# A change to a kernel

A Trainium2 kernel in raw Bass. Each change is traced through the code before it is run; then its result is given, and at the end why.

## The inputs

From the reference program:

~~~python
D_MODEL = 1024
BATCH = 1
SEQ = 1024
DEPTH = 1
D_MIX = D_MODEL
D_A = D_MIX // 2
D_B = D_MIX - D_A
CHUNK = 128
H_A = 4
HD_A = D_A // H_A
H_B = 4
HD_B = D_B // H_B
CONV_W = 31
D_FF = 4 * D_MODEL
IN_COLS = 2 * D_A + 2 * D_B
EPS = 1e-6
DEPTH_2 = 2
N_A_LAYERS = DEPTH_2 // 2
N_B_LAYERS = DEPTH_2 - N_A_LAYERS
QB = 128
DA_HEAD_DIM = 64
DA_HEADS = D_MODEL // (2 * DA_HEAD_DIM)
DA_QK = DA_HEADS * 2 * DA_HEAD_DIM
DA_V = DA_HEADS * 2 * DA_HEAD_DIM
DA_IN = 2 * DA_QK + DA_V + DA_V
LAMBDA_INIT = tuple(0.8 - 0.6 * math.exp(-0.3 * l) for l in range(N_A_LAYERS))
SB_HEAD_DIM = 64
SB_HEADS = D_MODEL // SB_HEAD_DIM
SB_W = SB_HEADS * SB_HEAD_DIM
SB_IN = SB_W + SB_W
ROPE_THETA = 500000.0
ROT_DIM = DA_HEAD_DIM // 4
RMS_EPS = 1e-6
_drawn_inputs = setup_inputs
def setup_inputs(seed=0):
    out = dict(first_inputs(seed))
    for name, value in second_inputs(seed + 1).items():
        if name != "x":
            out[name + "_2"] = value
    return out
def setup_inputs(seed=0):
    import zlib
    import numpy as np
    out = dict(_drawn_inputs(seed))
    spreads = {}
    factors = {'sgu_ln_g': 3.856,
     'sgu_ln_b': 8.0,
     'conv_ln_b': 4.939,
     'a_norm_2': 4.021,
     'a_q_norm_2': 8.0,
     'a_k_norm_2': 8.0,
     'a_lq1_2': 7.542,
     'a_lk1_2': 5.4,
     'a_lk2_2': 4.772,
     'a_subln_2': 6.245,
     'kv_norm_2': 7.005,
     'b_norm_2': 7.102}
    for name, (base, spread) in spreads.items():
        noise = np.random.default_rng([zlib.crc32(name.encode()), seed]).standard_normal(out[name].shape)
        drawn = base * np.exp(spread * noise) if base else spread * noise
        out[name] = __import__('jax').numpy.asarray(drawn.astype(out[name].dtype))
    for name, factor in factors.items():
        out[name] = (out[name] * factor).astype(out[name].dtype)
    return out
~~~

## The kernel

This version passes the check below. Parts that the changes do not touch are left out, as marked.

~~~python
import math
from contextlib import ExitStack
import concourse.bass as bass
from concourse import mybir
F32 = mybir.dt.float32
F16 = mybir.dt.float16
BF16 = mybir.dt.bfloat16
I32 = mybir.dt.int32
ALU = mybir.AluOpType
ACT = mybir.ActivationFunctionType
AX = mybir.AxisListType
P = 128
S = 1024
D = 1024
NT = S // P
# ... lines 16 to 31 left out
    def up(self, *key, by=1):
        self.n += by
        self.value[key] = self.n
        return self.sem, by
    def at(self, *key):
        return self.sem, self.value.get(key, 1)
    def last(self):
        return self.sem, self.n
class Nothing:
    def then_inc(self, sem, by):
        return self
class Program:
    def __init__(self, engine=None):
        self.engine, self.passed = engine, {}
    def wait_ge(self, sem, value):
        if sem and self.passed.get(sem.name, 0) < value:
            self.passed[sem.name] = value
            if self.engine:
                self.engine.wait_ge(sem, value)
# ... lines 51 to 62 left out
    def tensor_copy(self, *a):
        return self.engine.tensor_copy(*a) if self.engine else Nothing()
    def tensor_tensor(self, *a):
        return self.engine.tensor_tensor(*a) if self.engine else Nothing()
    def tensor_scalar(self, *a):
        return self.engine.tensor_scalar(*a) if self.engine else Nothing()
    def scalar_tensor_tensor(self, out, in0, scalar, in1, op0, op1):
        if not self.engine:
            return Nothing()
        return self.engine.scalar_tensor_tensor(out=out, in0=in0, scalar=scalar, in1=in1, op0=op0, op1=op1)
# ... lines 73 to 78 left out
    def reciprocal(self, *a):
        return self.engine.reciprocal(*a) if self.engine else Nothing()
# ... lines 81 to 89 left out
        self.turn, self.place, self.held, self.before, self.emptied = 0, {}, {}, {}, {}
# ... lines 91 to 101 left out
    def ap(self, key):
        return self.aps[self.place.get(key, 0)]
    def empty(self, keys, signal, *mark):
        up = signal.up(*mark)
        for key in keys:
            self.emptied[key] = signal.last()
        return up
# ... lines 109 to 138 left out
def block_kernel(nc, A):
    ctx = ExitStack()
    with ctx:
# ... lines 142 to 144 left out
        def sig(name):
            if name not in signals:
                signals[name] = Signal(ctx.enter_context(nc.semaphore("s_" + name)))
            return signals[name]
# ... lines 149 to 153 left out
        WS = RG[:, 8192:16384]
        ident = sb("ident", [P, P])
        ones = sb("ones", [P, P])
        OV = sb("OV", [P, 2304])
# ... lines 158 to 172 left out
        lamt = sb("lamt", [P, 8])
# ... lines 174 to 180 left out
        oss = sb("oss", [P, 16])
# ... lines 182 to 184 left out
        banks = Banks(PS)
# ... lines 186 to 190 left out
        def col(i, n=1):
            return scl[:, i:i + n]
# ... lines 193 to 279 left out
        AT = [OV[:, 0:1024], WS[:, 7168:8192]]
        def ea(u):
            return RG[:, 512 * u:512 * u + 512] if u < 4 else EA[u % 4]
        def e2(u):
            return RG[:, 2048 + 512 * u:2560 + 512 * u] if u < 3 else E2[u % 3]
        X3 = view_kt(R3)
        K2 = R1[:, :].bitcast(F16).rearrange("p (s k n) -> p s k n", s=2, k=8)
        V2 = view_kt(R2)
        Q2 = R3[:, 0:8192].bitcast(F16).rearrange("p (s k n) -> p s k n", s=2, k=8)
        EB = [WS[:, 1024 * i:1024 * i + 1024] for i in range(4)]
        EC = [WS[:, 4096 + 1024 * i:5120 + 1024 * i] for i in range(3)]
        AT2 = [OV[:, 1024 * i:1024 * i + 1024] for i in range(2)]
        def kept(u):
            return EB[2 + u] if u < 2 else EC[u % 3]
        XB3 = view_kt(R1)
        OUT = [R3[:, 1024 * i:1024 * i + 1024] for i in range(8)]
        turned_taps = 16
        taps_order = ([(0, w) for w in range(1, 11)]
                      + [(m, w) for w in range(1, TAPS - 10) for m, w in ((0, w + 10), (1, w))]
                      + [(m, w) for w in range(1, 11) for m, w in ((1, w + 20), (2, w))]
                      + [(2, w) for w in range(11, TAPS)] + [(3, w) for w in range(turned_taps + 1, TAPS)])
        ao_order = [(c, n, mi) for c in range(2) for n in range(2) for mi in range(4)]
        out_order = [(n, c, mi) for n in range(2) for c in range(2) for mi in range(4)]
        half_first = [(mi, n) for n in range(2) for mi in range(4)]
        tile_first = [(mi, n) for mi in range(4) for n in range(2)]
        q_units = [(c, t) for c in range(2) for t in range(4)] + [(c, t) for c in range(2) for t in range(4, 8)]
        qk_units = [(0, c, t) for c, t in q_units] + [(1, c, t) for c in range(2) for t in range(NT)]
        da_groups = [(i, range(h, h + n)) for i in range(NT) for n in [(4, 2, 1, 1, 1, 1, 1, 1)[i]]
                     for h in range(0, 8, n)]
        da_first = sum(i < 4 for i, _ in da_groups)
        def da_bank(u, c):
            if u < da_first:
                return 2 * (u % 3) + c
            return 2 * ((da_first + 2 * (u - da_first) + c) % 3)
        def da_width(u):
            i, hs = da_groups[u]
            return len(hs) * 128 * (i + 1)
        def da_scores(u, c):
            b = da_bank(u, c)
# ... lines 319 to 324 stand in the diff
                     for n in [(8, 4, 2, 2, 1, 1, 1, 1)[i]] for h in range(0, 16, n)]
        sb_last = {i: max(u for u, (j, _) in enumerate(sb_groups) if j == i) for i in range(NT)}
        sb_pieces = range(22, 30)
        def piece(a, u):
            at = 512 * (u - sb_pieces[0])
            return a[:, at:at + 512]
        def sb_pitch(i):
            return (128, 256, 512, 512)[i] if i < 4 else 1024
        def sb_scores(u):
            i, hs = sb_groups[u]
            z = PS[:, 1024 * (u % 3):1024 * (u % 3) + len(hs) * sb_pitch(i)]
            return z.rearrange("p (h k) -> p h k", h=len(hs))[:, :, 0:width(i)]
        def by_head(buffer, u):
            i, hs = sb_groups[u]
            return buffer[:, 0:len(hs) * width(i)].rearrange("p (h k) -> p h k", h=len(hs))
        def halves(n):
            return [(s, 512 * s, min(512, n - 512 * s)) for s in range((n + 511) // 512)]
        def sb_halves(u):
            i, hs = sb_groups[u]
            return halves(len(hs) * width(i))
        def width(i):
            return 128 * (i + 1)
        def down_order(c, n):
            return [("down", c, mi, n) for mi in range(8)]
        ff_middle = {c: down_order(c - 2, 0) + down_order(c - 2, 1) for c in range(2, 8)}
        ff_end = [down_order(6, 0), down_order(7, 0), down_order(6, 1) + down_order(7, 1)]
        def tensor(e):
            full = sig("bank_full")
            def product_t(i, m, n, rhs, key, bank=None, ready=None, between=None):
                b = banks.take(key) if bank is None else banks.take_at(key, bank)
                e.wait_ge(*sig("weight").at(i))
                e.wait_ge(*banks.free(key))
                last = 3 if w_wide(i) else 7
                for k in range(last + 1):
                    if between and k == 4:
                        between()
# ... lines 361 to 597 left out
            def up(c):
                for z, (mi, n) in enumerate(half_first):
                    if c == 0 and z == 2:
                        spread("norm2", 1)
                    product_t(UP[c], mi, n, h_rhs, ("up", c, mi, n), ready=h_ready("norm2", n),
                              between=(lambda: sums("norm2", 1)) if (c, z) == (0, 1) else None)
# ... lines 604 to 660 left out
            def scores(u):
                i, hs = da_groups[u]
                w = width(i)
                for c in range(2):
                    for q in range(0, da_width(u), 512):
# ... lines 666 to 676 left out
                    mm = [e.matmul(z[c][:, w - 128:w], identb[:, :], maskb[:, :], start=False, stop=True,
                                   skip_group_check=True) for c in range(2)]
                for c in range(2):
                    mm[c].then_inc(*full.up("za", u, c))
            def turn_a(v, part):
                if 0 <= v < N and part < len(halves(da_width(v))):
                    s, at, n = halves(da_width(v))[part]
                    b = banks.take_at(("ta", v, s), 6)
                    e.wait_ge(*sig("joined_a").at(v))
                    e.wait_ge(*banks.free(("ta", v, s)))
                    for x in range(0, n, 128):
                        mm = e.transpose(b[:, x:x + 128], ea(v)[:, at + x:at + x + 128], ident[:, :])
                    mm.then_inc(*full.up("ta", v, s))
            N = len(da_groups)
            scores(0)
            scores(1)
            product_n(28, NT - 1, ("gg", NT - 1, 0), bank=6)
            scores(2)
            product_n(29, NT - 1, ("gg", NT - 1, 1), bank=7)
            for u in range(2, N + 3):
                if u == 2:
                    scores(3)
                if 4 <= u < N:
                    scores(u)
                turn_a(u - 2, 0)
                if u == N + 2:
                    for i in range(4):
                        finish_turn(i, 0, i)
                if u >= 3:
                    v = u - 3
                    i, hs = da_groups[v]
                    for x, h in enumerate(hs):
                        if h % 4 == 0:
                            banks.take_at(("pva", i, h // 4), 7)
                            e.wait_ge(*banks.free(("pva", i, h // 4)))
                            e.wait_ge(*sig("bank_act").at("vv", 1, NT - 1))
# ... lines 713 to 719 stand in the diff
                turn_a(u - 2, 1)
                if u == N + 2:
                    for i in range(4):
                        finish_turn(i, 1, (i + 4) % 6)
            for z, (c, n, mi) in enumerate(ao_order):
                if z in (2, 3):
                    for i in (2 * z, 2 * z + 1):
                        finish_turn(i, 0)
                        finish_turn(i, 1)
                if z == 13:
                    sums("kv_norm_2", 0)
                if z == 14:
                    spread("kv_norm_2", 0)
                if z == 4:
                    banks.turn = 0
                product_t(30 + c, mi, n, h_rhs, ("ao", c, mi, n), bank=(2, 3, 4, 5)[z] if z < 4 else None,
                          ready=lambda k: sig("bank_dve").at("ot", 4 * n + 3, 1 if n else k // 4))
            for c in range(2):
                for z, (mi, n) in enumerate(half_first if c == 0 else tile_first):
                    if c == 0 and z == 1:
                        sums("kv_norm_2", 1)
                    if c == 0 and z == 2:
                        spread("kv_norm_2", 1)
                    product_t(32 + c, mi, n, h_rhs, ("k2", c, mi, n), ready=h_ready("kv_norm_2", n))
            for t in range(NT):
                for c in range(2):
                    product_n(34 + c, t, ("v2", c, t))
                if t == 4:
                    spread("b_norm_2", 0)
            for c in range(2):
                for z, (mi, n) in enumerate(half_first if c == 0 else tile_first):
                    if c == 0 and z == 0:
                        spread("b_norm_2", 1)
                    product_t(36 + c, mi, n, h_rhs, ("q2", c, mi, n), ready=h_ready("b_norm_2", n))
            for t in range(NT - 1):
# ... lines 755 to 767 left out
            def scores(groups):
# ... lines 769 to 777 left out
                for two in range(0, len(items), 2):
                    pair = items[two:two + 2]
                    w = width(pair[0][1])
# ... lines 781 to 798 left out
            N = len(sb_groups)
# ... lines 800 to 804 left out
            for u in range(1, N + 2):
                if u == 1:
                    scores([3])
                elif 2 < u < N - 1:
# ... lines 809 to 812 left out
                for part in range(2):
                    if 1 <= u < N + 1 and part < len(sb_halves(u - 1)):
# ... lines 815 to 822 left out
                    if u >= 2:
# ... lines 824 to 827 left out
                        for x, h, j in blocks[mid:] if part else blocks[:mid]:
# ... lines 829 to 833 left out
                            at = width(i) * x + 128 * j
# ... lines 835 to 868 left out
        def vector(e):
            full, step = sig("bank_full"), sig("dve_step")
            def measure(i):
                e.wait_ge(*sig("raw1" if i == 1 else "raw").at(i))
                e.tensor_reduce(w_col(i, 0), w_raw(i), AX.X, ALU.max,
                                apply_absolute_value=True).then_inc(*sig("w_peak").up(i))
            def power(inv, f, top, bits=14, key=None):
# ... lines 876 to 882 left out
                return e.reciprocal(f, inv)
# ... lines 884 to 904 left out
            def first_factor():
# ... lines 906 to 911 left out
                e.reciprocal(w_col(0, 2), w_inv(0)).then_inc(*sig("w_factor").up(0))
# ... lines 913 to 921 left out
            def feed(i, use):
                if (i, use) in LOW:
                    convert_low(LOW[i, use])
                if (i, use) in MEASURE:
                    measure(MEASURE[i, use])
# ... lines 927 to 934 left out
            def inverse(name, n):
                e.wait_ge(*sig("root").at(name, n))
                e.reciprocal(rs[:, 4 * n:4 * n + 4], st[:, 4 * n:4 * n + 4]).then_inc(*step.up())
# ... lines 938 to 960 left out
            def residual(X, k, n, key, i, j=0):
# ... lines 962 to 964 left out
                e.scalar_tensor_tensor(x, banks.ap(key), w_scale(i, j), x, ALU.mult,
                                       ALU.add).then_inc(*banks.empty([key], sig("bank_dve"), *key))
# ... lines 967 to 982 left out
            e.reciprocal(rs[:, 0:4], st[:, 0:4]).then_inc(*step.up())
# ... lines 984 to 991 left out
            def tokens_scale():
                e.wait_ge(*sig("x_root").at(1))
                e.reciprocal(rs[:, 4:8], st[:, 4:8]).then_inc(*step.up())
# ... lines 995 to 1034 left out
            def run_taps(k):
                for m, w in taps_order[taken[0]:taken[0] + k]:
                    first = turned_taps if m == 3 else 0
                    if w == first + 1:
                        e.wait_ge(*sig("glu").at(m, 1))
                        e.tensor_scalar(MIX[:, 4 + m, :], G[:, m, first:first + S], tap(first, m), gain("conv_b", m),
                                        ALU.mult, ALU.add).then_inc(*sig("conv_dve").up(m, first))
                    e.wait_ge(*sig("conv_dve").at(m, w - 1))
                    e.scalar_tensor_tensor(MIX[:, 4 + m, :], G[:, m, w:w + S], tap(w, m), MIX[:, 4 + m, :], ALU.mult,
                                           ALU.add).then_inc(*sig("conv_dve").up(m, w))
# ... lines 1045 to 1056 left out
            for j in range(3):
# ... lines 1058 to 1061 left out
                else:
                    e.scalar_tensor_tensor(bias_parts, bias_part, ident[0:3, j:j + 1], bias_parts, ALU.mult,
                                           ALU.add).then_inc(*step.up())
# ... lines 1065 to 1073 left out
            e.tensor_tensor(col(28), col(28), col(27), ALU.add).then_inc(*step.up())
# ... lines 1075 to 1106 left out
            e.tensor_tensor_reduce(LB0[:, 128:192], LB0[:, 128:192], LB0[:, 192:256], 1.0, 0.0, ALU.mult, ALU.add,
                                   lamt[:, 0:1])
            e.tensor_tensor_reduce(LB0[:, 256:320], LB0[:, 256:320], LB0[:, 320:384], 1.0, 0.0, ALU.mult, ALU.add,
                                   lamt[:, 1:2]).then_inc(*sig("lambda_sums").up())
            def attention_gains():
                e.wait_ge(*sig("lambda_exp").at())
                e.tensor_scalar(lamt[:, 4:5], lamt[:, 3:4], -LAM0, None, ALU.add).then_inc(*step.up())
                e.wait_ge(*step.last())
                e.tensor_tensor(lamt[:, 5:6], lamt[:, 4:5], lamt[:, 2:3], ALU.subtract).then_inc(*step.up())
# ... lines 1116 to 1146 left out
            e.reciprocal(rs[:, 16:24], st[:, 16:24]).then_inc(*step.up())
            for t in range(NT):
                e.wait_ge(*sig("v_gain").at(t))
                e.wait_ge(*step.last())
                e.scalar_tensor_tensor(V[:, t, :], V[:, t, :], rs[:, 16 + t:17 + t], lnb, ALU.mult,
                                       ALU.add).then_inc(*sig("v_norm").up(t))
# ... lines 1153 to 1178 left out
            def centre_factor(mi):
                c = 24 + 8 * mi
                e.wait_ge(*sig("bank_act").at("csum", mi))
                e.reciprocal(rs[:, c:c + 8], st[:, c:c + 8]).then_inc(*step.up())
# ... lines 1183 to 1210 left out
            def out_residual(part, n, c, mi):
# ... lines 1212 to 1214 left out
                e.scalar_tensor_tensor(x, banks.ap(key), col(31 + c) if part else w_scale(4 + c), x, ALU.mult,
                                       ALU.add).then_inc(*banks.empty([key], sig("bank_dve"), *key))
# ... lines 1217 to 1265 left out
            def up(c):
                for z in range(8):
                    if c == 0 and z == 1:
                        inverse("norm2", 1)
                        diagonal(("norm2", 0), ("norm2", 1), 4)
                    if c == 0 and z in (2, 3):
                        normalize("norm2", 1, XT, lambda k: SQ2n[:, k, :], range(4 * z - 8, 4 * z - 4))
                    feed(UP[c], z + 1)
                    if z == 0:
                        h_scale(UP[c], "norm2")
                    for y in range(z + 1) if c == 0 and z == 3 else [z] if c or z > 3 else []:
                        ff_square(c, y)
                e.wait_ge(*sig("ff_square").last())
                e.tensor_reduce(col(112 + c % 2), col(96 + 8 * (c % 2), 8), AX.X,
                                ALU.max).then_inc(*sig("ff_peak").up(c))
# ... lines 1281 to 1293 left out
            def final_factors(n):
                c = 4 * n
                e.wait_ge(*sig("final_root").at(n))
                e.reciprocal(rs[:, c:c + 4], st[:, c:c + 4]).then_inc(*step.up())
# ... lines 1298 to 1303 left out
                e.reciprocal(rs[:, 8 + c:12 + c], st[:, 8 + c:12 + c]).then_inc(*step.up())
# ... lines 1305 to 1341 left out
            def qk_norm(u):
# ... lines 1343 to 1350 left out
                e.tensor_reduce(oss[:, 0:8], g3(sqb), AX.X, ALU.add).then_inc(*sig("qk_sum").up(u))
# ... lines 1352 to 1359 left out
                e.reciprocal(orr[:, 8:16], orr[:, 0:8]).then_inc(*step.up())
# ... lines 1361 to 1398 left out
            for t in range(NT):
                if t == 0:
                    h_scale(28, "a_norm_2")
                    h_scale(29, "a_norm_2")
                    measure(30)
# ... lines 1404 to 1418 left out
                e.wait_ge(*sig("o_rs").at(0))
                e.tensor_tensor(o3, o3, r3, ALU.mult).then_inc(*sig("o_gated_dve").up(i, g))
            def finish_mean(bt4):
                l1, m = l_sum(0, 4 * bt4, 0, 32), oss2[:, 32 * bt4:32 * bt4 + 32]
                e.wait_ge(*sig("exp").at(da_first - 1 if bt4 == 0 else len(da_groups) - 1, 1))
                e.tensor_tensor(l1, l1, l1, ALU.mult).then_inc(*step.up())
                e.wait_ge(*step.last())
                e.wait_ge(*sig("o_sum").at(4 * bt4 + 3, 1))
                e.scalar_tensor_tensor(m, l1, EPS * P, m, ALU.mult, ALU.add).then_inc(*sig("o_mean").up(bt4))
            def finish_root(bt4):
                e.wait_ge(*sig("o_root").at(bt4))
                if bt4:
                    e.wait_ge(*sig("o_gated_dve").at(3, 1))
                e.reciprocal(rs[:, 32:64], st[:, 32:64]).then_inc(*sig("o_rs").up(bt4))
            def finish_factor():
                e.wait_ge(*sig("o_top").at())
                e.tensor_scalar(col(124), col(124), math.sqrt(P), None, ALU.mult).then_inc(*step.up())
                e.wait_ge(*step.last())
                power(col(61), col(125), col(124)).then_inc(*sig("o_factor").up())
            def finish_low(i, g):
                key = ("ot", i, g)
                e.wait_ge(*sig("o_high").at(i, g))
                low_half(HT[:, i, g, 0, :, :], HT[:, i, g, 1, :, :],
                         banks.ap(key).rearrange("p (k q) -> p k q", k=4), col(125)).then_inc(
                    *banks.empty([key], sig("bank_dve"), *key))
            def top(u, sides):
                n, w = len(da_groups[u][1]), width(da_groups[u][0])
                c, m = sides[0], da_scale(u, sides[0])
                if len(sides) == 2:
                    b = 512 * da_bank(u, 0)
                    z = PS[:, b:b + 1024].rearrange("p (c k) -> p c k", c=2)[:, :, 0:n * w]
                    z = z.rearrange("p c (h k) -> p c h k", h=n)
                    m = mx[:, m:m + 2 * n]
                    out = m.rearrange("p (c h) -> p c h", c=2)
                else:
                    z, m = da_scores(u, c), mx[:, m:m + 1]
# ... lines 1455 to 1460 stand in the diff
                    top(u, (0, 1))
                elif u < N:
                    top(u, (0,))
                    top(u, (1,))
# ... lines 1465 to 1483 stand in the diff
                    gg = GG[:, i, cols512(g)]
                    c0 = 8 * i + 4 * g
                    e.wait_ge(*full.at("pva", i, hs[-1]))
                    e.wait_ge(*sig("gg_gain").at(i))
                    e.wait_ge(*sig("o_square").at(i, g))
                    e.tensor_tensor(gg, banks.ap(("pva", i, g)), gg, ALU.mult).then_inc(
                        *banks.empty([("pva", i, g)], sig("o_out"), i, g))
                    e.tensor_reduce(oss2[:, c0:c0 + 4], sqb.rearrange("p (h e) -> p h e", h=4), AX.X,
                                    ALU.add).then_inc(*sig("o_sum").up(i, g))
                if da_first <= u < da_first + 8:
                    j = u - da_first
                    e.wait_ge(*sig("raw").at(31))
                    e.tensor_reduce(col(112 + j), w_raw(31)[:, 512 * j:512 * j + 512], AX.X, ALU.max,
                                    apply_absolute_value=True).then_inc(*step.up())
                if u == da_first + 8:
                    e.wait_ge(*step.last())
                    e.tensor_reduce(w_col(31, 0), col(112, 8), AX.X, ALU.max).then_inc(*sig("w_peak").up(31))
                if da_first + 9 <= u < da_first + 13:
                    t, g = NT - 2 + (u - da_first - 9) // 2, (u - da_first - 9) % 2
                    e.wait_ge(*sig("gg_gain").at(t))
                    e.tensor_reduce(col(29 + u - da_first), GG[:, t, cols512(g)], AX.X, ALU.max,
                                    apply_absolute_value=True).then_inc(*step.up())
                if u == da_first + 13:
                    e.wait_ge(*step.last())
                    e.tensor_reduce(col(123), col(32, 10), AX.X, ALU.max).then_inc(*sig("o_peak").up())
                if u == da_first + 5:
                    finish_mean(0)
                if u == da_first + 16:
                    finish_factor()
                if u == da_first + 11:
                    factor(31)
                if u == N:
                    finish_root(0)
                    for x in range(8):
                        finish_half(x % 4, x // 4)
                    for x in range(8):
                        finish_low(x % 4, x // 4)
            finish_mean(1)
            finish_root(1)
            for i in (4, 5, 6):
                finish_tile(i)
            for z, (c, n, mi) in enumerate(ao_order):
                if z in (2, 3):
                    for i in (2 * z, 2 * z + 1):
                        finish_low(i, 0)
                        finish_low(i, 1)
                if z == 4:
                    convert_low(31)
                if z == 13:
                    inverse("kv_norm_2", 0)
                    diagonal(("final_g", 1), ("kv_norm_2", 0), 0)
                if z % 8 == 0:
                    scale(30 + c, col(61))
                if z == 0:
                    e.wait_ge(*sig("x_back").at())
                residual(X3, 4 * c + mi, n, ("ao", c, mi, n), 30 + c)
                feed(30 + c, z % 8 + 1)
                if z >= 14:
                    normalize("kv_norm_2", 0, X3, lambda k: SQ2[:, k, :], range(4 * z - 56, 4 * z - 52))
            for c in range(2):
                for z, (mi, n) in enumerate(half_first if c == 0 else tile_first):
                    if c == 0 and z == 1:
                        inverse("kv_norm_2", 1)
                        diagonal(("kv_norm_2", 0), ("kv_norm_2", 1), 4)
                    if c == 0 and z in (2, 3):
                        normalize("kv_norm_2", 1, X3, lambda k: SQ2n[:, k, :], range(4 * z - 8, 4 * z - 4))
                    feed(32 + c, z + 1)
                    bank_low(("k2", c, mi, n), K2[:, 1, 4 * c + mi, cols512(n)])
                e.wait_ge(*sig("weight").at(32 + c))
                e.tensor_scalar(ksc[:, c:c + 1], w_inv(32 + c), HINV[:, 4:5], 2.0 ** 37, ALU.mult,
                                ALU.mult).then_inc(*sig("ksc").up(c))
            def b_h(n, before):
                diagonal(before, ("b_norm_2", n), 4 * n)
# ... lines 1557 to 1578 left out
            measure(40)
# ... lines 1580 to 1592 left out
            N = len(sb_groups)
# ... lines 1594 to 1603 left out
            for u in range(N + 3):
                if u != 3:
                    gated(u - 3)
                if u < N:
                    i, hs = sb_groups[u]
                    w, n = width(i), len(hs)
# ... lines 1610 to 1614 left out
                if u < N:
                    i, hs = sb_groups[u]
                    w = width(i)
# ... lines 1618 to 1638 left out
            for c in range(2):
                for t in range(NT):
# ... lines 1641 to 1649 left out
                    if (t, c) == (NT - 1, 1):
                        for x in range(2):
# ... lines 1652 to 1654 left out
                            e.scalar_tensor_tensor(h, banks.ap(key)[:, 0:256], cc, h, ALU.mult,
                                                   ALU.add).then_inc(*banks.empty([key], sig("bank_dve"), *key))
                    else:
                        e.wait_ge(*full.at("fo", t, c))
                        e.scalar_tensor_tensor(o, banks.ap(("fo", t, c)), cc, o, ALU.mult, ALU.add).then_inc(
                            *banks.empty([("fo", t, c)], sig("bank_dve"), "fo", t, c))
                    if (c, t) == (0, 1):
                        measure(41)
                    if (c, t) == (0, 3):
                        convert(41)
        def scalar(e):
            full = sig("bank_full")
            def convert(i):
# ... lines 1668 to 1671 left out
                if i == 31:
                    e.wait_ge(*full.at("pva", NT - 1, 7))
                    e.wait_ge(*sig("joined_a").at(len(da_groups) - 1))
# ... lines 1675 to 1716 left out
            e.activation(lamt[:, 6:7], epst[:, 0:1], ACT.Sqrt)
# ... lines 1718 to 1777 left out
            e.activation(lamt[:, 2:4], lamt[:, 0:2], ACT.Exp).then_inc(*sig("lambda_exp").up())
# ... lines 1779 to 1883 left out
            def up(c):
                for z in range(8):
                    if c == 0 and z == 1:
                        root("norm2", 1)
                    if c == 0 and z in (2, 3):
                        normalize("norm2", 1, lambda k: SQ2n[:, k, :], range(4 * z - 8, 4 * z - 4))
                    feed(UP[c], z + 1)
                    for y in range(z + 1) if c == 0 and z == 3 else [z] if c or z > 3 else []:
                        ff_relu(c, y)
                    if c == 0 and z == 4:
                        total(7)
# ... lines 1895 to 1938 left out
            def qk_square(u):
# ... lines 1940 to 1947 left out
                e.activation(orr[:, 0:8], oss[:, 0:8], ACT.Sqrt, bias=epst[:, 0:1], scale=1.0 / 64).then_inc(
# ... lines 1949 to 1994 left out
            e.activation(lamt[:, 7:8], epst[:, 0:1], ACT.Exp).then_inc(*sig("table").up())
# ... lines 1996 to 2005 left out
                e.activation(st[:, 32:64], oss2[:, 32 * bt4:32 * bt4 + 32], ACT.Sqrt, scale=1.0 / P).then_inc(*sig("o_root").up(bt4))
            def turned(v, part):
                if 0 <= v < N and part < len(halves(da_width(v))):
                    s, at, n = halves(da_width(v))[part]
                    e.wait_ge(*full.at("ta", v, s))
                    if v >= 2:
                        i, hs = da_groups[v - 2]
                        e.wait_ge(*full.at("pva", i, hs[-1]))
                    e.copy(AT[v % 2][:, at:at + n], banks.ap(("ta", v, s))[:, 0:n]).then_inc(
                        *banks.empty([("ta", v, s)], sig("turned_a"), v, s))
            def exp(u, c):
                i, hs = da_groups[u]
                w = width(i)
                out = ea(u) if c == 0 else e2(u)
                e.wait_ge(*sig("top_a").at(u, c) if u >= da_first else sig("top_a").at(u, 1))
                if c == 0 and u >= 4:
                    e.wait_ge(*full.at("ta", u - 4, halves(da_width(u - 4))[-1][0]))
                if c == 1 and u >= 3:
                    e.wait_ge(*sig("joined_a").at(u - 3))
                held = [("za", u, c, q) for q in range(0, da_width(u), 512)]
                if c == 0 or u >= da_first:
                    m = da_scale(u, c)
                    m = mx[:, m:m + len(hs) * (1 if u >= da_first else 2)]
                    e.wait_ge(*sig("constants").at("ssc"))
                    e.activation(m, m, ACT.Copy, scale=ssc).then_inc(*sig("top_scaled").up(u, c))
                    e.wait_ge(*sig("top_scaled").at(u, c))
                for x, h in enumerate(hs):
                    j = da_scale(u, c, x)
                    ex = e.activation(out[:, w * x:w * x + w], da_scores(u, c)[:, w * x:w * x + w], ACT.Exp,
                                      bias=mx[:, j:j + 1], scale=ssc, accum_out=l_sum(c, i, h))
                ex.then_inc(*banks.empty(held, sig("exp"), u, c))
            N = len(da_groups)
            for u in range(N + 4):
                if u == 0:
                    e.wait_ge(*sig("weight").at(30))
                if u < N:
# ... lines 2042 to 2048 stand in the diff
                    bo = banks.ap(("pva", i, g))
                    e.wait_ge(*full.at("pva", i, hs[-1]))
                    if (i, g) != (0, 0):
                        e.wait_ge(*(sig("o_sum").at(i, 0) if g else sig("o_sum").at(i - 1, 1)))
                    e.activation(sqb, bo, ACT.Square).then_inc(*sig("o_square").up(i, g))
                if u < N:
                    exp(u, 1)
                if u == 2:
                    gate_silu(NT - 1)
                    e.wait_ge(*sig("table").at())
                    e.activation(lamt[:, 7:8], epst[:, 0:1], ACT.Exp)
                    turned(0, 0)
                if u >= 2:
                    turned(u - 1, 0)
                for x in {N + 1: range(4), N + 2: range(4, 8)}.get(u, ()):
                    finish_high(x % 4, x // 4)
            finish_root(1)
            convert(31)
            for z, (c, n, mi) in enumerate(ao_order):
                if z in (2, 3):
                    for i in (2 * z, 2 * z + 1):
                        finish_high(i, 0)
                        finish_high(i, 1)
                if z == 13:
                    root("kv_norm_2", 0)
                square("kv_norm_2", n, 4 * c + mi, X3, sig("bank_dve").at("ao", c, mi, n))
                feed(30 + c, z % 8 + 1)
                if z >= 14:
                    normalize("kv_norm_2", 0, lambda k: SQ2[:, k, :], range(4 * z - 56, 4 * z - 52),
                              full.at("ao", 1, 3, 0))
            for c in range(2):
                for z, (mi, n) in enumerate(half_first if c == 0 else tile_first):
                    if c == 0 and z == 1:
                        root("kv_norm_2", 1)
                    if c == 0 and z in (2, 3):
# ... lines 2084 to 2128 left out
            def turned(v, part):
                if 0 <= v < N and part < len(sb_halves(v)):
                    s, at, n = sb_halves(v)[part]
                    e.wait_ge(*full.at("tb", v, s))
                    if v >= 2:
                        i, hs = sb_groups[v - 2]
                        e.wait_ge(*full.at("pvb", i, hs[-1]))
                    e.copy(AT2[v % 2][:, at:at + n], banks.ap(("tb", v, s))[:, 0:n]).then_inc(
                        *banks.empty([("tb", v, s)], sig("turned_b"), v, s))
# ... lines 2138 to 2141 left out
            N = len(sb_groups)
            for u in range(N + 4):
                if u < N:
# ... lines 2145 to 2152 left out
                if u == 3:
                    turned(0, 0)
                    turned(0, 1)
                    turned(1, 0)
                if u > 3:
                    turned(u - 2, 1)
                if u < N:
# ... lines 2160 to 2172 left out
                if u == 3:
                    turned(1, 1)
                if u > 2:
                    turned(u - 1, 0)
# ... lines 2177 to 2194 left out
        def gpsimd(e):
            def across(top, peak):
                return e.partition_all_reduce(top, peak, P, bass.bass_isa.ReduceOp.max)
            def measure(i):
                if i in BOUNDED:
                    return
                e.wait_ge(*sig("w_peak").at(i))
                across(w_col(i, 1), w_col(i, 0)).then_inc(*sig("w_top").up(i))
            def total(i):
                e.wait_ge(*sig("w_sum").at(i))
                across(w_col(i, 1), w_col(i, 0)).then_inc(*sig("w_top").up(i))
            def feed(i, use):
                if (i, use) in MEASURE:
                    measure(MEASURE[i, use])
            def add_square(name, n, k):
                for j in range(2 if name == "final" else 1):
# ... lines 2211 to 2213 left out
                    if k:
                        acc = squares_at(name, n, 0, j)
                        e.tensor_tensor(acc, acc, squares_at(name, n, k, j), ALU.add).then_inc(
                            *sig("square_sum_0" if j == 0 and name == "final" else "square_sum").up(name, n, k))
            e.wait_ge(*sig("gain_peak").at())
            across(scl[:, 12:18], scl[:, 6:12]).then_inc(*sig("gain_top").up("norms"))
            across(scl[:, 26:28], scl[:, 24:26]).then_inc(*sig("gain_top").up("conv"))
            e.wait_ge(*sig("w_peak").at(0))
            across(col(78, 2), col(72, 2)).then_inc(*sig("w_top").up(0))
# ... lines 2223 to 2225 left out
            across(col(90), col(86)).then_inc(*sig("gated_top").up())
# ... lines 2227 to 2231 left out
            def up(c):
                for z in range(8):
                    feed(UP[c], z + 1)
                e.wait_ge(*sig("ff_peak").at(c))
                across(col(121 + c % 2), col(112 + c % 2)).then_inc(*sig("ff_top").up(c))
# ... lines 2237 to 2245 left out
                feed(DOWN[7], j + 1)
                add_square("final", 0, j)
            for j, key in enumerate(ff_end[2]):
                feed(DOWN[key[1]], j % 8 + 9)
                if j >= 8:
                    add_square("final", 1, j - 8)
            g3 = lambda a: a.rearrange("p (g d) -> p g d", g=8)
            for u, (which, c, t) in enumerate(qk_units):
                q = qkb(u)
                e.wait_ge(*sig("qk_scaled").at(u))
                if u:
                    e.wait_ge(*sig("rotated").at(u - 1))
                cc = rope[:, t, 0:16].rearrange("p (o d) -> p o d", o=1).broadcast_to([P, 8, 16])
                ns = rope[:, t, 16:24].rearrange("p (o d) -> p o d", o=1).broadcast_to([P, 8, 8])
                sn = rope[:, t, 24:32].rearrange("p (o d) -> p o d", o=1).broadcast_to([P, 8, 8])
                r3 = lambda i: rp[:, i, :].rearrange("p (g d) -> p g d", g=8)
                e.wait_ge(*sig("rope_in").at())
                e.tensor_tensor(r3(0), g3(q)[:, :, 0:16], cc, ALU.mult)
                e.tensor_tensor(r3(1)[:, :, 0:8], g3(q)[:, :, 8:16], ns, ALU.mult)
                e.tensor_tensor(r3(1)[:, :, 8:16], g3(q)[:, :, 0:8], sn, ALU.mult).then_inc(*sig("pool_step").up())
                e.wait_ge(*sig("pool_step").last())
                e.tensor_tensor(g3(q)[:, :, 0:16], r3(0), r3(1), ALU.add).then_inc(*sig("rotated").up(u))
                feed(22 + 2 * which + c, t + 1)
            for c in range(2):
                for t in range(NT):
                    feed(26 + c, t + 1)
            e.wait_ge(*sig("constants").at("subln"))
            for t in range(NT):
                gg = GG[:, t, :].rearrange("p (h e) -> p h e", h=8)
                e.wait_ge(*sig("bank_act").at("gg", t, 1))
                e.tensor_tensor(gg, gg, subln.rearrange("p (o e) -> p o e", o=1).broadcast_to([P, 8, P]),
                                ALU.mult).then_inc(*sig("gg_gain").up(t))
            def finish_tile(i):
                r3 = rs[:, 32 + 8 * (i % 4):40 + 8 * (i % 4)].rearrange("p (h o) -> p h o", o=1).broadcast_to([P, 8, P])
                o3 = GG[:, i, :].rearrange("p (h e) -> p h e", h=8)
# ... lines 2281 to 2289 stand in the diff
                feed(30 + c, z % 8 + 1)
            for c in range(2):
                for z in range(8):
                    feed(32 + c, z + 1)
            for t in range(NT):
                for c in range(2):
                    feed(34 + c, t + 1)
            for c in range(2):
                for z in range(8):
                    feed(36 + c, z + 1)
            measure(40)
            for i in range(NT):
                e.wait_ge(*sig("g_peak").at(i))
                across(col(32 + i), col(24 + i)).then_inc(*sig("g_top").up(i))
            measure(41)
        def sync(e):
            def load(i):
                name = "raw1" if i == 1 else "raw"
                if i > 1:
                    e.wait_ge(*sig("weight").at(0 if i == 2 else i - 1))
                if i == 31:
                    e.wait_ge(*sig("bank_full").at("ta", 3, 0))
                    e.wait_ge(*sig("joined_a").at(2))
                e.dma_start(w_raw(i).rearrange("p (k n) -> p k n", k=4 if w_wide(i) else 8),
                            w_source(i)).then_inc(*sig(name).up(i, by=16))
            for t in range(NT):
                if t == 4:
                    for j in range(2):
                        e.dma_start(w_raw(0)[:, 2048 * j:2048 * j + 2048].rearrange("p (k n) -> p k n", k=4),
                                    w_source(0)[:, 4 * j:4 * j + 4, :]).then_inc(
                            *(sig("raw").up(0, 1, by=16) if j else sig("raw0").up(0, 0, by=16)))
                    e.wait_ge(*sig("x_in1").at())
                e.dma_start(X0[:, t, :], A["x"][0, 128 * t:128 * t + 128, :]).then_inc(*sig(f"x_in{t}").up(by=16))
            load(1)
            e.dma_start(cent, A["c_cent"]).then_inc(*sig("small_in").up(by=16))
# ... lines 2325 to 2337 left out
            e.wait_ge(*sig("bank_full").at("za", len(da_groups) - 1, 1))
# ... lines 2339 to 2391 left out
    row, col = i[:, None], i[None, :]
# ... lines 2393 to 2420 left out
~~~

## The check

Each version is built for the chip and then run in the instruction-level simulator with its race detector on. The run must end, and the outputs must be finite and agree with the reference within bounds. A version can fail by a data race, a semaphore race, a deadlock, NaN or inf, wrong values, a read of memory that it has not written, or a refusal by the build. The simulator fills memory that was never written with NaN and refuses most reads of bytes that still belong to an earlier tile.

## Change 1, to the kernel above

~~~diff
--- before.py
+++ after.py
@@ -319,6 +319,8 @@
             return PS[:, 512 * b:512 * b + da_width(u)]
         def da_scale(u, c, x=0):
             return 8 * (u % 4) + c * len(da_groups[u][1]) + x
+        def da_ratio(v, j, n):
+            return oss[:, 8 * (v % 2) + 4 * j:8 * (v % 2) + 4 * j + n]
         def l_sum(c, i, h, n=1):
             return ls[:, 64 * c + 8 * i + h:64 * c + 8 * i + h + n]
         sb_groups = [(i, [*range(h, h + n, 2), *range(h + 1, h + n, 2)]) for i in range(NT)
@@ -713,7 +715,7 @@
                         bo = banks.ap(("pva", i, h // 4))
                         for j in range(i + 1):
                             at = width(i) * x + 128 * j
-                            e.wait_ge(*sig("turned_a").at(v, at // 512))
+                            e.wait_ge(*(sig("turned_late").at(v) if at // 512 else sig("turned_a").at(v, 0)))
                             mm = e.matmul(bo[:, 128 * (h % 4):128 * (h % 4) + 128], AT[v % 2][:, at:at + 128],
                                           VV[:, j, 128 * h:128 * h + 128], start=(j == 0), stop=(j == i))
                     mm.then_inc(*full.up("pva", i, hs[-1]))
@@ -1455,6 +1457,15 @@
                     out = m
                 e.wait_ge(*full.at("za", u, sides[-1]))
                 e.tensor_reduce(out, z, AX.X, ALU.max, negate=True).then_inc(*sig("top_a").up(u, sides[-1]))
+            def turned_late(v):
+                if 0 <= v < N and len(halves(da_width(v))) == 2:
+                    s, at, n = halves(da_width(v))[1]
+                    e.wait_ge(*full.at("ta", v, s))
+                    if v >= 2:
+                        i, hs = da_groups[v - 2]
+                        e.wait_ge(*full.at("pva", i, hs[-1]))
+                    e.tensor_copy(AT[v % 2][:, at:at + n], banks.ap(("ta", v, s))[:, 0:n]).then_inc(
+                        *banks.empty([("ta", v, s)], sig("turned_late"), v))
             N = len(da_groups)
             for u in range(N + 4):
                 if u < da_first:
@@ -1465,19 +1476,15 @@
                 if 1 <= u < N + 1:
                     v = u - 1
                     i, hs = da_groups[v]
-                    w, n = width(i), len(hs)
-                    a, a2 = ea(v), e2(v)
-                    ri, ro = oss[:, 8 * (v % 2):8 * (v % 2) + n], oss[:, 8 * (v % 2) + 4:8 * (v % 2) + 4 + n]
+                    n = len(hs)
                     e.wait_ge(*sig("exp").at(v, 1))
-                    e.reciprocal(ri, l_sum(1, i, hs[0], n)).then_inc(*step.up())
+                    if v >= 2:
+                        e.wait_ge(*sig("joined_a").at(v - 2))
+                    e.reciprocal(da_ratio(v, 0, n), l_sum(1, i, hs[0], n)).then_inc(*step.up())
                     e.wait_ge(*step.last())
-                    e.scalar_tensor_tensor(ro, l_sum(0, i, hs[0], n), lamt[:, 5:6], ri, ALU.mult,
-                                           ALU.mult).then_inc(*step.up())
-                    e.wait_ge(*step.last())
-                    for x in range(n):
-                        ax = a[:, w * x:w * x + w]
-                        join = e.scalar_tensor_tensor(ax, a2[:, w * x:w * x + w], ro[:, x:x + 1], ax, ALU.mult, ALU.add)
-                    join.then_inc(*sig("joined_a").up(v))
+                    e.scalar_tensor_tensor(da_ratio(v, 1, n), l_sum(0, i, hs[0], n), lamt[:, 5:6], da_ratio(v, 0, n),
+                                           ALU.mult, ALU.mult).then_inc(*sig("ratio").up(v))
+                turned_late(u - 2)
                 if 3 <= u < N + 3 and da_groups[u - 3][1][-1] % 4 == 3:
                     i, hs = da_groups[u - 3]
                     g = hs[-1] // 4
@@ -2042,7 +2049,6 @@
                     exp(u, 0)
                 if u == N:
                     finish_root(0)
-                turned(u - 2, 1)
                 if 3 <= u < N + 3 and da_groups[u - 3][1][-1] % 4 == 3:
                     i, hs = da_groups[u - 3]
                     g = hs[-1] // 4
@@ -2281,9 +2287,25 @@
                 e.wait_ge(*sig("o_rs").at(i // 4))
                 e.wait_ge(*sig("o_out").at(i, 1))
                 e.tensor_tensor(o3, o3, r3, ALU.mult).then_inc(*sig("o_gated_pool").up(i))
-            measure(31)
-            e.wait_ge(*sig("o_peak").at())
-            across(col(124), col(123)).then_inc(*sig("o_top").up())
+            def join(v):
+                i, hs = da_groups[v]
+                w = width(i)
+                e.wait_ge(*sig("ratio").at(v))
+                e.wait_ge(*sig("exp").at(v, 1))
+                n = len(hs)
+                for x in range(n):
+                    b = e2(v)[:, w * x:w * x + w]
+                    e.tensor_scalar(b, b, da_ratio(v, 1, n)[:, x:x + 1], None, ALU.mult).then_inc(*sig("pool_step").up())
+                e.wait_ge(*sig("pool_step").last())
+                a, b = ea(v)[:, 0:n * w], e2(v)[:, 0:n * w]
+                e.tensor_tensor(a, a, b, ALU.add).then_inc(*sig("joined_a").up(v))
+            for v in range(len(da_groups)):
+                join(v)
+                if v == da_first + 8:
+                    measure(31)
+                if v == da_first + 13:
+                    e.wait_ge(*sig("o_peak").at())
+                    across(col(124), col(123)).then_inc(*sig("o_top").up())
             finish_tile(7)
             for z, (c, n, mi) in enumerate(ao_order):
                 add_square("kv_norm_2", n, 4 * c + mi)
~~~

### Trace

1. The diff, in order.
 - `da_ratio` names slices of `oss` (SBUF): slot `v % 2`, with the reciprocal at offset 0 and the ratio at offset 4.
 - Tensor engine: the PV matmuls wait on `turned_late` for the second 512 columns and on `turned_a` for the first.
 - Vector: new `turned_late(v)` copies the second half of the transposed scores from PSUM bank 6 to `AT[v % 2]`. It is called as `turned_late(u - 2)`.
 - Vector: the per-head joins are removed. The reciprocal and ratio stay, with a new wait on `joined_a(v - 2)` and a new semaphore `ratio`.
 - Scalar: `turned(u - 2, 1)` is removed.
 - Pool: new `join(v)` for all groups (in-place scaling of `e2(v)`, then an add into `ea(v)`, then `joined_a`). `measure(31)` moves behind join `da_first + 8`, and the `o_top` reduction behind join `da_first + 13`.

2. Sizes. `da_groups` uses 4, 2, 1, 1, 1, 1, 1, 1 heads per group for tiles 0 to 7, so the group counts are 2, 4, 8, 8, 8, 8, 8, 8. Hence `da_first` = 22 and N = 54. Widths are 512, 512, 384 and 512 for u < 22, one half each. From u = 22 they are 640, 768, 896 and 1024, two halves each. `turned_late` therefore acts only for v = 22 to 53, and the old scalar call with part 1 acted on the same set.

3. `oss` reuse. Group v writes the slot that group v-2 used, and the pool reads the ratio of v-2 in `join(v - 2)`. Vector runs `e.wait_ge(*sig("joined_a").at(v - 2))` before the reciprocal. The reciprocal to ratio dependence keeps `step.up()` and `step.last()`, as the Trainium skill's VectorE page requires for a same-engine read after write. n is at most 4, so 4 + 4 fits the slot of 8. Closed.

4. Pool join. The reads of `e2(v)` and `ea(v)` follow `exp.at(v, 1)`. Scalar issues `exp(v, 0)` before `exp(v, 1)` on the same semaphore. Each `tensor_scalar` increments `pool_step`, and `e.wait_ge(*sig("pool_step").last())` precedes the add, so the write to `e2` is ordered before its read. Is `e2(v)` overwritten early? `exp(u, 1)` waits for `joined_a(u - 3)`, which now comes after the pool's last use. `ea` is protected by the wait on `ta(u - 4)`, and `ta` itself waits for `joined_a`. All operands are in SBUF, so the rule that GpSimd cannot touch PSUM is kept.

5. Weight 31. `load(31)` waits for `ta(3, 0)` and `joined_a(2)`, which still cover the RG pieces `ea(0..3)` and `e2(0..2)`. `measure(31)` sits after join 30, which needs ratio 30 at vector u = 31; `w_peak(31)` is at vector u = 30 and `factor(31)` at u = 33. `o_peak` is at u = 35, the pool reduction comes after join 35 (ratio at u = 36), and `finish_factor` is at u = 38. Each is produced before vector blocks on it. Closed.

6. Bank 6. `turn_a(v, 1)` waits for `banks.free`, which is the scalar copy of half 0. `turn_a(v + 1, 0)` waits for the vector copy of half 1 through `banks.empty([("ta", v, s)], sig("turned_late"), v)`. The body of `free` is left out, but each key has one emptying signal. The AT write waits for `pva` of group v-2, and the two halves occupy separate columns.

7. Middle trip, u = 40. Tensor issues `scores(40)`, `turn_a(38, 0)`, PV of 37, then `turn_a(38, 1)`. PV of 37 needs `turned_late(37)`, done in vector trip 39; that needs `ta(37, 1)` from tensor trip 39, which needs scalar's `turned(37, 0)` in scalar trip 38. Scalar trip 38 issues `exp(38, 0)`, perhaps `o_square` of 35 (needs PV of 35, tensor trip 38, hence `turned_late(35)` in vector trip 37), `exp(38, 1)`, then `turned(37, 0)`. That last waits for `ta(37, 0)` in tensor trip 39, whose `scores(39)` needs `exp(38, 0)` and `exp(37, 1)`, both already issued. No cycle appears in the steady state.

8. Last trips: does vector reach `turned_late(53)` before something it waits for depends on that copy? The call is `turned_late(u - 2)`, so v = 53 falls in vector trip u = 55 = N + 1. Trip u = 54 = N ends with
 `finish_root(0)`, eight `finish_half(x % 4, x // 4)`, and eight `finish_low(x % 4, x // 4)`.
 `finish_low` opens with `e.wait_ge(*sig("o_high").at(i, g))`, so vector must see `o_high` for i = 0..3 with g = 0 and g = 1 before it leaves trip 54.

9. The other side of that wait. Scalar calls `finish_high` by `{N + 1: range(4), N + 2: range(4, 8)}`, so x = 4..7 (g = 1) is at the end of scalar trip 56. Earlier in that trip the condition `3 <= u < N + 3 and da_groups[u - 3][1][-1] % 4 == 3` holds: group 53 is tile 7, head 7, and 7 % 4 = 3. Scalar therefore first runs `e.wait_ge(*full.at("pva", i, hs[-1]))` for tile 7, head 7. The body of `finish_high` is left out, but its place in scalar's program is printed, and the later calls in the `ao_order` loop are for tiles 4 to 7 only.

10. Who signals `pva` for tile 7, head 7? Tensor in trip 56 with v = 53. Width is 1024 and n = 1, so `at` = 128 * j. For j = 4 `at // 512` = 1, and the line waits on `sig("turned_late").at(53)`. Only vector trip 55 raises it.
 The circle is:
 - vector, trip 54: waits for `o_high(0, 1)` from scalar;
 - scalar, trip 56: waits for `pva(7, 7)` from tensor;
 - tensor, trip 56: waits for `turned_late(53)` from vector;
 - vector raises that only in trip 55, after trip 54.

11. Could another route free it? Tensor's `finish_turn(i, 1, (i + 4) % 6)` also comes after the PV block of trip 56, so the g = 1 transposes are behind the same wait. Removing scalar's `turned(u - 2, 1)` took away the old producer: it ran in scalar trip 55, before scalar's wait on `pva(7, 7)`, and did not depend on vector leaving trip 54. With the old code vector's last needed product, `joined_a(53)`, was in trip 54 ahead of the finish block. The new copy is needed one trip later.

12. Does the circle depend on timing? Vector and scalar wait in program order, and tensor's wait stands in front of its matmul. Group 52 does not break earlier: `turned_late(52)` is in vector trip 54 ahead of the finish block, so PV of 52 completes, as do tensor's `finish_turn(i, 0, i)` in trip 56 and scalar's x = 0..3 in trip 55. Vector gets through `finish_low` for x = 0..3 and stops at x = 4.

13. Remaining places. Pool has `join(53)` (its ratio is in vector trip 54, before the finish block) and then `finish_tile(7)`, which waits for `o_out(7, 1)`, also behind the stuck vector. The vector copy is fp32 from PSUM to SBUF, which VectorE may do.

14. Weighing. Slots, banks, buffer reuse and the Pool operands close, and no race was found ahead of the tail. The circle among vector trip 54, scalar trip 56 and tensor trip 56 is closed on every schedule, since each link is a printed wait in program order. The forecast is a deadlock near the end of the first attention, on the last group's second half.

Verdict before the run: it deadlocks (chance of passing: 3 in 100).

### Result

The version deadlocked.

~~~text
DeadlockException: Deadlock detected!
simulate(): machine quiescent with 42 timeline(s) still parked — deadlock:
  core 0 I-147: parked on SemWait { wait: SyncWait { sync_type: semaphore, id: 106, ant_name: Some("s_weight"), wait_mode: sem_ge_imm, wait_value: Some(35), wait_reg: None }, receive_overhead_ns: 0 }
  core 0 I-15515: parked on SemWait { wait: SyncWait { sync_type: semaphore, id: 124, ant_name: Some("s_turned_late"), wait_mode: sem_ge_imm, wait_value: Some(32), wait_reg: None }, receive_overhead_ns: 29 }
  core 0 I-1742: parked on SemWait { wait: SyncWait { sync_type: semaphore, id: 100, ant_name: Some("s_bank_full"), wait_mode: sem_ge_imm, wait_value: Some(685), wait_reg: None }, receive_overhead_ns: 4 }
  core 0 I-5295: parked on SemWait { wait: SyncWait { sync_type: semaphore, id: 192, ant_name: Some("s_o_high"), wait_mode: sem_ge_imm, wait_value: Some(5), wait_reg: None }, receive_overhead_ns: 7 }
  core 0 I-5297: parked on Device
~~~

## Trying a fix

Step 10 of the trace already found this circle. `s_turned_late` at 32 is tensor's wait for group 53, the last of groups 22 to 53; `s_o_high` at 5 is vector in `finish_low(0, 1)`; `s_bank_full` at 685 is likely scalar's `pva` wait. The finish block must follow `turned_late(53)`.

~~~diff
--- before.py
+++ after.py
@@ -1520,5 +1520,5 @@
                 if u == da_first + 11:
                     factor(31)
-                if u == N:
+                if u == N + 1:
                     finish_root(0)
                     for x in range(8):
~~~

`turned_late(53)` now precedes every `finish_low`. It needs `ta(53, 1)` from tensor trip 55, which needs `joined_a(53)`, `turned(53, 0)` and the copy of group 52, none of them behind the finish block. Tensor then completes `pva(7, 7)` and scalar reaches the last `finish_high` calls. No other vector work moves across the block, and no count changes. The remaining risk is a second fault in the Pool joins or left-out finish helpers that the deadlock hid. Chance of passing: 87 in 100.

The patched version passed the check.

The run bears out that moving the block breaks the circle; the patched version was not run on a chip. The patch cures the fault and keeps the whole change, but orders slightly more than needed: `finish_root(0)`, the `finish_half` calls and `finish_low` for x = 0 to 3 now also follow the copy of group 53. The try's sentence that the finish block must follow `turned_late(53)` is therefore too strict: of that block, only the `finish_low` calls for x = 4 to 7 have to. Both readings marked likely or left-out (`s_bank_full`, the finish helpers) stay unproven.

## Why change 1 failed

The deciding rule comes from the code: each engine meets its waits in program order, so a copy must stand ahead of any wait in its own engine that depends, through the others, on that copy.

Before the change the scalar engine's `turned(u - 2, 1)` made this copy in its trip 55, without waiting for vector's finish block.

A chip would hang on the same unsatisfiable waits, which the Trainium skill's page on debugging hangs lists as a cause (not run).

The trace in hindsight. The forecast of a deadlock was right. Steps 8 to 10 decided it, and they hold.

Step 6 leaned on the left-out body of `free`, step 9 on that of `finish_high`, and step 13 took the copy as fp32 without a printed bank dtype. The deadlock shows that the circle closes; that it closes on every schedule, step 12's point, rests on the printed program order. The `s_o_high` wait at the fifth increment agrees with step 12, where x = 0 to 3 get through. The pass of the patched version, in the simulator only, supports the closings of steps 3 to 6.

To carry over. When a per-trip copy moves from one engine's software-pipelined loop to another's, check the last trips: the copy must be issued before any wait in the new engine's program that depends, through the other engines, on that copy.
